# A change to a kernel

A Trainium2 kernel in raw Bass. Each change is traced through the code before it is run; then its result is given, and at the end why.

## The inputs

From the reference program:

~~~python
D_MODEL = 1024
BATCH = 1
SEQ = 512
DEPTH = 1
CTX_LEN = 256
GRID_W = 64
A_HEADS = 4
A_DK = 128
A_DV = 128
A_KW = A_HEADS * A_DK
A_VW = A_HEADS * A_DV
A_CHUNK = 64
B_WIDTH = 512
HYENA_ORDER = 2
HYENA_SHORT = 3
HYENA_EMB = 33
HYENA_BANDS = (HYENA_EMB - 1) // 2
HYENA_FFN = 64
HYENA_FAST_DECAY = 0.3
HYENA_SLOW_DECAY = 1.5
HYENA_TARGET = 1e-2
HYENA_SHIFT = 0.05
HYENA_L1_EPS = 1e-6
D_FF = 2816
N_MOD = 9
RMS_EPS = 1e-6
COL_V = 0
COL_FFW = COL_V + A_VW
COL_FBW = COL_FFW + A_KW
COL_Q = COL_FBW + A_KW
COL_G = COL_Q + A_KW
COL_HY = COL_G + A_VW
COL_MERGE = COL_HY + 3 * B_WIDTH
IN_COLS = COL_MERGE + 2 * D_MODEL
DEPTH_2 = 2
D_MIX = D_MODEL
HEAD_DIM = 64
CONV_CH = D_MIX // 4
CONV_K = 3
ATT_HEADS = D_MIX // 2 // HEAD_DIM
ATT_KV_HEADS = 2
ATT_GROUP = ATT_HEADS // ATT_KV_HEADS
WINDOW = 128
BLOCK = 128
GLA_HEADS = D_MIX // 4 // HEAD_DIM
GLA_DK = HEAD_DIM
GLA_DV = HEAD_DIM
GLA_RANK = 16
GLA_NORMALIZER = 16.0
GLA_CHUNK = 32
N_MOD_2 = 6
ROPE_BASE = 10000.0
def setup_inputs(seed=0):
    out = dict(first_inputs(seed))
    for name, value in second_inputs(seed + 1).items():
        if name != "x":
            out[name + "_2"] = value
    return out
def setup_inputs(seed=0):
    import zlib
    import numpy as np
    out = dict(_drawn_inputs(seed))
    spreads = {}
    factors = {'ctx': 8.0,
     'c_ctx': 8.0,
     'mod_b': 2.809,
     'hgrn_lb_logits': 8.0,
     'hyena_conv_b': 6.863,
     'hyena_freq1': 5.181,
     'hyena_freq2': 7.065,
     'b_mod_2': 2.707,
     'norm1_g_2': 3.669,
     'norm2_g_2': 18.112,
     'attn_sink_2': 64.0,
     'gla_gate_b_2': 5.022,
     'gla_norm_g_2': 37.866,
     'final_norm_g_2': 21.373}
    for name, (base, spread) in spreads.items():
        noise = np.random.default_rng([zlib.crc32(name.encode()), seed]).standard_normal(out[name].shape)
        drawn = base * np.exp(spread * noise) if base else spread * noise
        out[name] = __import__('jax').numpy.asarray(drawn.astype(out[name].dtype))
    for name, factor in factors.items():
        out[name] = (out[name] * factor).astype(out[name].dtype)
    return out
~~~

## The kernel

This version passes the check below. Parts that the changes do not touch are left out, as marked.

~~~python
import itertools
from contextlib import ExitStack
from contextlib import contextmanager
import numpy as np
import concourse.bass as bass
from concourse import mybir
ALU = mybir.AluOpType
ACT = mybir.ActivationFunctionType
AX = mybir.AxisListType
F32 = mybir.dt.float32
F32R = mybir.dt.float32r
U8 = mybir.dt.uint8
I32 = mybir.dt.int32
P = 128
D = 1024
KC = D // P
NX = 512
# ... lines 18 to 21 left out
ALLCH = NT // CH
F_THIRDS = (8, 8, 6)
DFF = sum(F_THIRDS) * P
# ... lines 25 to 31 left out
HD = 64
# ... lines 33 to 38 left out
VEC_AT = {}
# ... lines 40 to 44 left out
class Tally:
# ... lines 46 to 48 left out
    def now(self, name, more=0, share=1):
        base = self.n.get(name, 0) // share + more
        per = self.per.get(name, 0) // share
        return self.i * per + base if self.i is not None and per else base
    def passed(self, name, count=1):
        self.n[name] = self.n.get(name, 0) + count
    def next(self, name, count=1):
        self.passed(name, count)
        return self.now(name)
    @contextmanager
    def turns(self, i, turns, **per):
        before = dict(self.n)
        self.i, self.per = i, per
        yield
        for name in set(self.n) | set(per):
            grew = self.n.get(name, 0) - before.get(name, 0)
            per_turn = per.get(name, 0)
            assert grew == per_turn, (name, grew, per_turn)
            self.n[name] = self.n.get(name, 0) + grew * (turns - 1)
# ... lines 68 to 71 left out
    def place(self, kind, back=0):
        return (self.n.get(kind, 0) - back) % 2
    def free(self, kind, back=0):
        return self.read(kind, back, 1)
    def read(self, kind, back=1, more=2):
        base = (self.n.get(kind, 0) - back) // 2 + more
        per = self.per.get(kind, 0) // 2
        return self.i * per + base if self.i is not None and per else base
def memory_map():
# ... lines 81 to 86 left out
    for name, words in (
        ("ident", P), ("ones", P), ("blk", 2), ("rot", P), ("reset", NT), ("masks", 2 * 8 * HD // 4),
# ... lines 89 to 96 left out
def build(nc, ins, out):
    A = memory_map()
    base = (nc.sbuf_base + 31) // 32 * 32
    arena_words = (nc.sbuf_usable_end - base) // 4 - A["arena"]
    with ExitStack() as ctx:
# ... lines 102 to 110 left out
        ident, ones, rot = (fixed(n, [P]) for n in ("ident", "ones", "rot"))
        blk = fixed("blk", [2])
        reset = fixed("reset", [NT])
        masks = fixed("masks", [2, 8, HD], U8)
# ... lines 115 to 180 left out
        def unit_space(tag, w, toks, nsub):
            r = {}
            for name, shape in (("lf", [NT]), ("cum", [NT]), ("eq", [NT]), ("ek", [NT]), ("ktok", [NT]),
                                ("S", [6, P])):
                r[name] = arena(f"{tag}_{name}", shape, w)
# ... lines 186 to 204 left out
        masks32 = arena("masks32", [2, 8, HD], 15360, I32)
# ... lines 206 to 227 left out
        avt = arena("avt", [ALLCH, P], 12288 + 5 * NT)
        araw = arena("araw", [2, NT], 2 * NT)
        rope = arena("rope", [2, NX], 4 * NT)
        arot = arena("arot", [NX], 10 * NT)
        sl = at("sl", [2, 648], A["xx_hi"])
        pr = at("pr", [2, 648], A["xx_hi"] + 2 * 648)
        pT = at("pT", [4, 640], A["xx_hi"] + 4 * 648)
        ao = at("ao", [2, NT], A["xx_hi"] + 4 * 648 + 4 * 640)
        rsum = at("rsum", [2, 2], A["xx_hi"] + 4 * 648 + 4 * 640 + 2 * NT)
        ps = ctx.enter_context(nc.psum_tensor("ps", [P, 4, 1024], F32))
        cb_wide = ps[:, 0:2, :]
        def gslot(s):
            return ps[:, s, :]
        def in_two(ap):
            return ap.rearrange("p (b t) -> p b t", b=2)
        def gparts(s, with_ctx):
            return in_two(gslot(s))[:, :, 0:NT // 2] if with_ctx else gslot(s)[:, 0:NX]
# ... lines 245 to 253 left out
        def vec(name, i=0, n=1):
            a, _ = VEC_AT[name]
            return vecs[:, a + i:a + i + n]
        def semaphore(name):
            return ctx.enter_context(nc.semaphore(name))
# ... lines 259 to 262 left out
        dve_step = semaphore("dve_step")
# ... lines 264 to 333 left out
        rope_landed = semaphore("rope_landed")
        rope_done = semaphore("rope_done")
        exp_ready = semaphore("exp_ready")
        late_turned = semaphore("late_turned")
        inv_sums = semaphore("inv_sums")
# ... lines 339 to 344 stand in the diff
        landed = [semaphore(f"landed{s}") for s in range(RAW)]
        mod_landed = [semaphore(f"mod_landed{s}") for s in range(2)]
        slot_free = [semaphore(f"slot_free{s}") for s in range(2)]
        misc_free = [semaphore(f"misc_free{s}") for s in range(2)]
        p_clear, s_clear, s_step = semaphore("p_clear"), semaphore("s_clear"), semaphore("s_step")
        own_ready = semaphore("own_ready")
        k_stored = [semaphore(f"k_stored{s}") for s in range(5)]
        def tile_slot(tally):
            return tally.n.get("tile_used", 0) % RING
        def pe_tile(pe, tally, groups, order=None, half_done=None):
# ... lines 355 to 357 left out
            for gi, blocks in enumerate(groups):
                slot = tally.take("group")
                pe.wait_ge(slot_free[slot], tally.free("group", 1))
                for bi, (j, spans) in enumerate(blocks):
# ... lines 362 to 364 left out
                    for pi, (w, part) in enumerate(((w_hi, 0), (w_hi, 1), (w_lo, 0))):
                        for rhs, col, n in spans:
                            last = pe.matmul(gslot(slot)[:, col:col + n], w, rhs[part],
# ... lines 368 to 373 left out
        def pe_pair(pe, tally, steps, spans, order):
            s = tile_slot(tally)
            slots, frees = [], []
            for _ in range(2):
                slots.append(tally.take("group"))
                frees.append(tally.free("group", 1))
            for k, t in itertools.product(range(steps), range(2)):
# ... lines 381 to 387 left out
                for pi, (w, part) in enumerate(((w_hi, 0), (w_lo, 0), (w_hi, 1))):
                    if t == 0 and part == 1:
                        pe.wait_ge(order[0], order[1] + k + 1)
                    for rhs, col, n in spans(k):
                        last = pe.matmul(gslot(slots[t])[:, col:col + n], w, rhs[part],
# ... lines 393 to 396 left out
        def pe_x_step(pe, tally, k, with_ctx):
# ... lines 398 to 403 left out
            for pi, (w, part) in enumerate(((w_hi, 0), (w_hi, 1), (w_lo, 0))):
                for rhs, col, n in x_spans(k, with_ctx):
                    last = pe.matmul(gslot(slot)[:, col:col + n], w, rhs[part],
# ... lines 407 to 434 left out
        def pe_x_tiles(pe, tally, count, with_ctx, order=None, spans=x_spans):
            for n in range(count):
                pe_tile(pe, tally, [[(k, spans(k, with_ctx)) for k in range(KC)]], order if n == 0 else None)
        def split_tile(act, tally):
# ... lines 439 to 447 left out
            act.activation(wr_hi[:, s, :], raw[:, s % RAW, :], ACT.Copy).then_inc(tile_hi, 1)
            act.wait_ge(tile_hi, tally.next("tile_hi"))
        def dve_low_tile(dve, tally):
# ... lines 451 to 453 left out
            s = tally.n.get("tile_hi", 0) % RING
            dve.wait_ge(tile_hi, tally.next("tile_hi"))
            dve.tensor_tensor(wr_lo[:, s, :], raw[:, s % RAW, :], wr_hi[:, s, :], ALU.subtract).then_inc(tile_lo, 1)
        def act_proj(act, tally, dst, n, func=ACT.Copy, done=None):
# ... lines 458 to 461 left out
            for pi, (o, a, b) in enumerate(pieces):
                ins = act.activation(o, gslot(slot)[:, a:b], func)
# ... lines 464 to 470 left out
        def skip_tiles(tally, tiles, groups=None):
# ... lines 472 to 480 left out
        def dve_mod_tile(dve, tally, j, vectors, product):
            place = tally.place("mod_used")
            want = 16 * (tally.n.get("mod_used", 0) // 2 + 1 - NFREQ)
# ... lines 484 to 498 left out
        def dve_mod_bias(dve, tally, bias, m, vectors):
            dve.tensor_tensor(mods[:, bass.ds(m, 4), 0:vectors], modacc[:, :, 0:vectors],
                              vecs[:, bass.ds(m + bias, 4)].unsqueeze(2).broadcast_to([P, 4, vectors]), ALU.add
# ... lines 502 to 515 left out
        def pe_spread(pe, tally, first, n, groups=1):
# ... lines 517 to 519 left out
            for c in range(n // P):
                for half in range(groups):
                    k = 2 * (first + c) + half
                    f = slice(half * HD, (half + 1) * HD) if groups == 2 else slice(0, P)
                    last = pe.matmul(m[f, c * P:(c + 1) * P], inv[:, k:k + 1].broadcast_to([P, P // groups]),
                                     ident[:, :], start=True, stop=True)
            last.then_inc(misc_done, 1)
            tally.passed("misc_done")
        def pe_square_sums(pe, tally, squares, n, step=(ssq_step, "ssq_step"), ready=(sq_ready, "sq_ready")):
# ... lines 529 to 594 left out
        def norm_out(part, m, ffn):
            if ffn:
                return xa[part][:, m, :, 0:NX // 2], xa[part][:, m, :, NX // 2:NT // 2]
            return in_two(xx[part][:, m, :]), in_two(xc[part][:, m, :])
        def act_norm(act, tally, with_ctx, shift=0, final=False, both=False, ffn=False):
# ... lines 600 to 663 left out
        def dve_norm(dve, tally, with_ctx, shift=0, scale=0, gain=None, final=None, both=False, before=None, ffn=False):
            n = NT if with_ctx else NX
            if final is None:
# ... lines 667 to 669 left out
                if gain is not None:
                    dve.tensor_tensor(scv[:, :, :], scv[:, :, :],
                                      gain.unsqueeze(2).broadcast_to([P, KC, 2]), ALU.mult).then_inc(dve_step, 1)
# ... lines 673 to 733 left out
        def pe_ffn(pe, tally, with_ctx):
            x_before = tally.n.get("x_ready", 0)
            tally.passed("x_ready", KC)
            for third, F in enumerate(F_THIRDS):
# ... lines 738 to 740 left out
                turns = F // 2 - (third == 0)
                with pe.Fori(0, turns) as i, tally.turns(i, turns, tile_used=4, group=4):
                    pe_x_tiles(pe, tally, 4, with_ctx, spans=xa_spans)
                before = tally.n.get("hid_ready", 0)
                tally.passed("hid_ready", F)
                with pe.Fori(0, 2) as i, tally.turns(i, 2, tile_used=4, group=4):
# ... lines 747 to 749 left out
        def act_ffn(act, tally, with_ctx, both=False):
            n = NT if with_ctx else NX
            for third, F in enumerate(F_THIRDS):
                with act.Fori(0, F // 2) as i, tally.turns(i, F // 2, tile_used=4, group=4, tile_hi=4, hhi_ready=2):
                    for q in range(2):
# ... lines 755 to 764 left out
                        act.activation(hid[0][:, bass.ds(i * 2 + q, 1), 0:n], ff_raw[:, q:q + 1, 0:n],
                                       ACT.Copy).then_inc(hhi_ready, 1)
# ... lines 767 to 781 left out
                else:
                    with act.Fori(0, 2) as i, tally.turns(i, 2, tile_used=4, group=4, tile_hi=4):
# ... lines 784 to 786 left out
        def dve_ffn(dve, tally, with_ctx, gate, factor, plan=None, both=False):
# ... lines 788 to 791 left out
            for third, F in enumerate(F_THIRDS):
                vectors = loops[2 * third]
                with dve.Fori(0, F // 2) as i, tally.turns(i, F // 2, tile_used=4, group=4, hhi_ready=2, hid_ready=2, tile_hi=4,
# ... lines 795 to 845 left out
                else:
                    with dve.Fori(0, 2) as i, tally.turns(i, 2, tile_used=4, group=4, mod_used=4 if vectors else 0,
# ... lines 848 to 853 left out
        def dve_residual(dve, tally, slot, m, with_ctx, before=H, wide=False, last=False):
            for v, (a, b) in enumerate(((0, NX), (NX, NT))[:2 if with_ctx else 1]):
# ... lines 856 to 858 left out
                if wide:
                    stream = H[:, bass.ds(m, 1), a:b].rearrange("p o (b t) -> p o b t", b=2)
                    ins = dve.scalar_tensor_tensor(out=stream, in0=in_two(gslot(slot))[:, :, a // 2:b // 2].unsqueeze(1),
                                                   scalar=hgv[:, bass.ds(m, 1), v], in1=stream,
                                                   op0=ALU.mult, op1=ALU.add)
                else:
                    ins = dve.scalar_tensor_tensor(out=H[:, bass.ds(m, 1), a:b], in0=gslot(slot)[:, a:b].unsqueeze(1),
# ... lines 866 to 884 left out
        def pe_unit_head(pe, tally, U):
# ... lines 886 to 889 left out
            for c in range(ALLCH):
                last = pe.transpose(m[:, c * P:(c + 1) * P], U["ek"][:, c * CH:(c + 1) * CH], ident[:, :])
# ... lines 892 to 894 left out
        def pe_unit(pe, tally, U, q, k, vt, nsub, toks, ktok_ready, ahead, head):
# ... lines 896 to 916 left out
            for li in range(len(LEVELS)):
# ... lines 918 to 923 left out
                per = HD // LEVELS[li]
                for c in range(nch):
                    for j in range(nsub):
                        r = slice(j * HD, (j + 1) * HD) if nsub == 2 else slice(0, P)
                        last = pe.matmul(m[:, j * NX + c * HD:j * NX + (c + 1) * HD], Z[r, c * CH:(c + 1) * CH],
# ... lines 929 to 938 left out
            for c in range(nch):
                cc = slice(c * CH, (c + 1) * CH)
                at_order = order.index(c)
                for j in range(nsub):
                    f = slice(j * HD, (j + 1) * HD) if nsub == 2 else slice(0, P)
# ... lines 944 to 951 left out
        def pe_gated_unit(pe, tally, U, vt, toks, ktok_ready, between, head, gate):
# ... lines 953 to 964 left out
            for li in range(len(LEVELS)):
# ... lines 966 to 971 left out
                per = HD // LEVELS[li]
                for c in range(nch):
                    for j in range(2):
                        r = slice(j * HD, (j + 1) * HD)
                        last = pe.matmul(m[:, j * NX + c * HD:j * NX + (c + 1) * HD], Z[r, c * CH:(c + 1) * CH],
# ... lines 977 to 984 left out
            for c in range(nch):
                cc = slice(c * CH, (c + 1) * CH)
                at_order = order.index(c)
                for j in range(2):
                    f = slice(j * HD, (j + 1) * HD)
# ... lines 990 to 1016 left out
        def act_unit_head(act, tally, U, toks, scale):
# ... lines 1018 to 1021 left out
            act.activation(U["ktok"][:, :], mslot(ms)[:, 0:NT], ACT.Copy).then_inc(misc_free[ms], 1)
# ... lines 1023 to 1034 left out
        def act_gated_unit(act, tally, U, toks, scale, clear, between):
# ... lines 1036 to 1038 left out
            for h in range(2):
                f = slice(h * HD, (h + 1) * HD)
                ins = act.activation(U["S"][f, 1:6, f], src[f, :, f], ACT.Copy)
# ... lines 1042 to 1058 left out
        def act_gated_head(act, tally, U, toks, scale):
# ... lines 1060 to 1063 left out
            act.activation(U["ktok"][:, :], mslot(ms)[:, 0:NT], ACT.Copy).then_inc(misc_free[ms], 1)
            act.wait_ge(misc_free[ms], tally.read("misc_done"))
        def act_put(act, tally, U, li, nsub, toks, ms, done, read):
            b, bw, nch = LEVELS[li], U["bw"], toks // CH
            act.wait_ge(misc_done, done)
            for n in range(HD // b):
# ... lines 1070 to 1072 left out
                src = mslot(ms).rearrange("p (j c t) -> p j c t", j=2, t=HD)[keys, 0:nsub, 0:nch, n * b:(n + 1) * b]
                ins = act.activation(dst, src, ACT.Copy)
                if n < HD // b - 1:
# ... lines 1076 to 1079 left out
        def dve_cum(dve, tally, U):
            bw = U["bw"]
            cum, lf = U["cum"][:, :], U["lf"][:, :]
            if not bw:
                dve.tensor_tensor_scan(cum, reset[:, :], lf, 0.0, ALU.mult, ALU.add).then_inc(dve_step, 1)
                dve.wait_ge(dve_step, tally.next("dve_step"))
                last = chunks(cum)[:, :, CH - 1:CH].broadcast_to([P, ALLCH, CH])
                dve.tensor_tensor(chunks(U["ek"][:, :]), last, chunks(cum), ALU.subtract).then_inc(decay_in, 1)
                dve.wait_ge(decay_in, tally.next("decay_in"))
            else:
# ... lines 1090 to 1094 left out
                total = chunks(fwd)[:, :, CH - 1:CH].broadcast_to([P, ALLCH, CH])
                dve.tensor_tensor(chunks(cum), total, chunks(U["ek"][:, :]), ALU.subtract).then_inc(decay_in, 1)
                dve.wait_ge(decay_in, tally.next("decay_in"))
        def dve_seam(dve, tally, U, li, toks):
# ... lines 1099 to 1103 left out
            a = a.unsqueeze(2).broadcast_to([P, n, 2, b])
# ... lines 1105 to 1114 left out
        def dve_unit(dve, tally, U, q, k, nsub, toks, oacc, ahead, head, clear=False):
# ... lines 1116 to 1129 left out
            def put(li):
# ... lines 1131 to 1141 left out
                dve.copy_predicated(dst, mk.broadcast_to([P, nsub, nch, HD // b, b]), src).then_inc(misc_free[ms], 1)
                dve.wait_ge(misc_free[ms], tally.read("misc_done"))
            if nsub == 1:
                ms = tally.take("misc_done")
                dve.wait_ge(misc_done, tally.now("misc_done"))
                dve.tensor_tensor(chunks(U["P"][:, 0, 0:toks]), chunks(mslot(ms)[:, 0:toks]),
                                  ident[:, :].unsqueeze(1).broadcast_to([P, nch, CH]), ALU.mult
# ... lines 1149 to 1158 left out
            for n_, c in enumerate(order[:5]):
                src = add[:, c * P:(c + 1) * P]
                if nsub == 2:
                    src = U["Z"][:, 1, c * P:(c + 1) * P]
                    dve.tensor_tensor(halves(src, HD), halves(add[:, c * P:(c + 1) * P], HD),
                                      blk[:, :].unsqueeze(1).unsqueeze(3).broadcast_to([P, 1, 2, HD]), ALU.mult).then_inc(dve_step, 1)
# ... lines 1165 to 1169 left out
                    ins = dve.scalar_tensor_tensor(out=dst, in0=U["S"][:, n_, :], scalar=U["dec"][:, c:c + 1], in1=src,
                                                   op0=ALU.mult, op1=ALU.add)
# ... lines 1172 to 1215 left out
        def dve_gated_unit(dve, tally, U, q, k, toks, clear, gate, between):
# ... lines 1217 to 1219 left out
            def put(li):
# ... lines 1221 to 1231 left out
                dve.copy_predicated(dst, mk.broadcast_to([P, 2, nch, HD // b, b]), src).then_inc(misc_free[ms], 1)
# ... lines 1233 to 1245 left out
                dve.scalar_tensor_tensor(out=U["S"][:, n_ + 2, :], in0=U["S"][:, n_ + 1, :], scalar=U["dec"][:, c:c + 1],
                                         in1=U["S"][:, n_ + 2, :], op0=ALU.mult, op1=ALU.add).then_inc(s_step, 1)
# ... lines 1248 to 1269 left out
        def act_head_norm(act, tally, count, n, width, squares, oacc, gates, out_pair, first, before, between):
# ... lines 1271 to 1277 left out
            for h in range(count):
                ms = tally.take("misc_done")
                act.wait_ge(misc_free[ms], tally.read("misc_done"))
                act.activation(out_pair[0][:, first + h, 0:n], gates[:, h, 0:n], ACT.Copy).then_inc(ohi_ready, 1)
# ... lines 1282 to 1317 left out
        def pe_filter_rows(pe, o, t):
            m = pe_filter_slot(pe, f"h{o}{t}")
            for h in range(2):
                f = slice(h * HD, (h + 1) * HD)
# ... lines 1322 to 1340 left out
        def pe_filters(pe, tally):
            m = pe_filter_slot(pe, "z1")
            for h in range(2):
                last = pe.matmul(m[h * HD:(h + 1) * HD, 0:NX], fw1[:, :], fz[:, h * NX:(h + 1) * NX],
# ... lines 1345 to 1348 left out
            for h in range(2):
                f = slice(h * HD, (h + 1) * HD)
# ... lines 1351 to 1377 left out
        def act_filters(act, tally):
# ... lines 1379 to 1395 left out
            def first_rows(o):
                act.wait_ge(folded_ready[o], 2)
                act.activation(folded[o][0:1, 0, 1, 0, :], ed[0][0:1, 1, 1, :], ACT.Copy).then_inc(row_ready, 1)
                act.activation(folded[o][0:1, 1, 1, 0, :], ed[0][0:1, 1, 0, :], ACT.Copy).then_inc(row_ready, 1)
            def split(s):
                act.wait_ge(landed[s % RAW], 16 * (s // RAW + 1))
                act.activation(wr_hi[:, s, :], raw[:, s % RAW, :], ACT.Copy).then_inc(tile_hi, 1)
# ... lines 1403 to 1409 left out
            def freq(o, c):
# ... lines 1411 to 1417 left out
                if c == 0:
                    if stores[4]:
                        act.wait_ge(k_stored[4], stores[4])
                    act.activation(fst[:, 4, :], src, ACT.Copy).then_inc(act_step, 1)
                    act.wait_ge(act_step, tally.next("act_step"))
                if c == 4:
                    act.activation(fst[0:1, 4, :], src[0:1, :], ACT.Copy).then_inc(act_step, 1)
                    act.wait_ge(act_step, tally.next("act_step"))
                act.activation(st, src, ACT.Copy).then_inc(freed, 1)
                act.wait_ge(freed, read)
                if c == 4:
                    act.activation(fst[0:1, 0, :], fzero[0:1, :], ACT.Copy).then_inc(act_step, 1)
# ... lines 1430 to 1470 left out
        def pool_filters(pool):
            pool.memset(ssq_first[:, :], 0.0).then_inc(ssq_step, 1)
            def pairs(q):
# ... lines 1474 to 1491 left out
            def positions(m):
                place = (pos_row[:, m, :].unsqueeze(2) if m < 4 else pos_col[:, m - 4, :].unsqueeze(1))
                grid = H[:, m, 0:NX].rearrange("p (r c) -> p r c", c=64)
                nc.gpsimd.tensor_tensor(grid, grid, place.broadcast_to([P, 8, 64]), ALU.add).then_inc(pos_ready, 1)
            pairs(0)
            fold(0)
            pairs(1)
            fold(1)
            pairs(2)
            fold(2)
            pairs(3)
# ... lines 1503 to 1518 left out
        def dve_filters(dve, tally):
# ... lines 1520 to 1522 left out
            def argument(layer):
# ... lines 1524 to 1535 left out
                for part in (TWO_PI_HI, 2 * np.pi - TWO_PI_HI):
                    dve.scalar_tensor_tensor(out=x, in0=fk[:, :], scalar=-float(part), in1=x,
# ... lines 1538 to 1570 left out
            def finish():
                n = 2 * NFREQ
                dve.tensor_tensor(mods[:, 0:n, :], early_acc[:, :, :],
                                  vecs[:, bias:bias + n].unsqueeze(2).broadcast_to([P, n, 2]), ALU.add
# ... lines 1575 to 1613 left out
        def pe_values(pe, tally, count, vt, order=None):
            pe_pair(pe, tally, KC, lambda k: x_spans(k, True), order)
            for h in range(1, count + 1):
                if 1 < h < count:
                    pe_x_tiles(pe, tally, 1, True)
                if h:
# ... lines 1620 to 1624 left out
                    for c in range(ALLCH):
                        last = pe.transpose(m[:, c * P:(c + 1) * P], vt[:, (h - 1) % 2, c * P:(c + 1) * P],
                                            ident[:, :])
                    last.then_inc(misc_done, 1)
                    tally.passed("misc_done")
        def act_values(act, tally, count, vt):
            m0 = tally.n.get("misc_done", 0)
# ... lines 1632 to 1670 left out
        def act_gates(act, tally):
            def high(h):
                act.wait_ge(gated, tally.next("gated"))
                act.activation(oab[0][:, h, :], g1s[:, h, :], ACT.Copy).then_inc(ohi_ready, 1)
# ... lines 1675 to 1681 left out
        def act_forget(act, tally, u):
# ... lines 1683 to 1685 left out
            act.activation(unit(u1, u, 4)["lf"][:, :], gslot(slot)[:, 0:NT], ACT.Sigmoid).then_inc(slot_free[slot], 1)
# ... lines 1687 to 1746 left out
        def dve_hgrn(dve, tally):
# ... lines 1748 to 1760 left out
            for _ in range(4):
# ... lines 1762 to 1794 left out
            for _ in range(2):
# ... lines 1796 to 1835 left out
        def pe_hyena(pe, tally):
            pe.wait_ge(dft_landed, 32)
            for g in range(4):
                for o in range(2):
# ... lines 1840 to 1843 left out
                    for t in range(4):
                        last = pe.transpose(m[:, t * P:(t + 1) * P], hfold[:, t // 2, t % 2 * P:(t % 2 + 1) * P],
                                            ident[:, :])
# ... lines 1847 to 1875 left out
        def act_hyena(act, tally):
# ... lines 1877 to 1883 left out
            for g in range(4):
# ... lines 1885 to 1891 left out
                act.activation(oab[0][:, 4 + g, :], hvs[g % 2][:, 0, :], ACT.Copy).then_inc(ohi_ready, 1)
# ... lines 1893 to 1986 left out
        def pe_merge(pe, tally):
# ... lines 1988 to 1990 left out
            with pe.Fori(0, 2) as i, tally.turns(i, 2, tile_used=4, group=8):
# ... lines 1992 to 1994 left out
            before = tally.n.get("y_ready", 0)
            tally.passed("y_ready", KC)
            with pe.Fori(0, 2) as i, tally.turns(i, 2, tile_used=4, group=4):
                for q in range(4):
                    pe_tile(pe, tally, [[(k, spans(yy, k)) for k in range(KC)]], (y_ready, before) if q == 0 else None)
        def act_merge(act, tally):
            act.preload_act_table_set(LOG_EXP)
            for m in range(KC):
# ... lines 2003 to 2005 left out
                act.activation(yy[0][:, m, :], gate_at(2 * m), ACT.Copy).then_inc(yhi_ready, 1)
# ... lines 2007 to 2012 left out
        def dve_merge(dve, tally):
# ... lines 2014 to 2018 left out
            for m in range(KC):
                a, b = gate_at(2 * m), gate_at(2 * m + 1)
                tally.passed("tile_used")
                for half, t in enumerate((a, b)):
# ... lines 2023 to 2027 left out
                    dve.tensor_tensor(t, gslot(slot)[:, 0:NX], t, ALU.mult).then_inc(slot_free[slot], 1)
# ... lines 2029 to 2064 left out
        def pe_gla(pe, tally, toks):
# ... lines 2066 to 2073 left out
            for k in range(KC):
                for pi, (w, part) in enumerate(((0, 0), (0, 1), (1, 0))):
                    for rhs, col, n in x_spans(k, True):
                        last = pe.matmul(m[0:32, col:col + n], lrs[w][:, k, :], rhs[part],
# ... lines 2078 to 2104 left out
        def act_gla(act, tally, layer, toks):
# ... lines 2106 to 2110 left out
            act.activation(lrs[0][:, :, :], lrw[:, :, :], ACT.Copy).then_inc(lrw_hi, 1)
# ... lines 2112 to 2114 left out
            for t in range(2):
# ... lines 2116 to 2118 left out
                act.activation(gq[:, t, :], gslot(slot)[:, 0:NT], ACT.Copy, scale=HD ** -0.5
# ... lines 2120 to 2167 left out
            def load_rope():
                act.dma_start(rope[:, :, :], ins["rope"]).then_inc(rope_landed, 16)
                act.preload_act_table_set(LOG_EXP)
                act_proj(act, tally, araw[:, 0, 0:toks], toks)
            def first_queries():
                act_proj(act, tally, araw[:, 1, 0:toks], toks)
            act_head_norm(act, tally, 2, toks, HD, hsq2, oacc2, gg, mo, 6, load_rope, first_queries)
        def dve_gla(dve, tally, layer, toks):
# ... lines 2176 to 2209 left out
            dve.tensor_copy(blkf[:, :].rearrange("p (h f) -> p h f", h=2),
                            blk[:, :].unsqueeze(2).broadcast_to([P, 2, HD])).then_inc(dve_step, 1)
# ... lines 2212 to 2261 left out
        def act_conv2(act, tally, layer, toks):
            for t in range(2):
                act.activation(mo[0][:, t, 0:toks], hx[:, 4 + t, 0:toks], ACT.Copy).then_inc(ohi_ready, 1)
# ... lines 2265 to 2296 left out
        def att_items(toks):
            return [(c, s, qb) for c in range(4) for qb in range(toks // P) for s in range(2)]
        def key_parts(qb):
            ctx = [4, 5]
            if qb >= XCH:
                return [(ctx, 512)], 0
            if qb == XCH - 1:
                return [(ctx, 256), ([qb - 1, qb], 512)], 0
            local = [b for b in (qb - 1, qb, qb + 1) if b >= 0]
            return [(local, 512 - len(local) * P), (ctx, 512)], 5 - len(local)
        def key_blocks(qb):
            return [b for blocks, _ in key_parts(qb)[0] for b in blocks]
        def pe_rope(pe, tally, src, back):
            pe.wait_ge(slot_free[tally.place("group", back)], tally.read("group", back))
            place = tally.place("misc_done")
            pe.wait_ge(misc_free[place], tally.free("misc_done"))
# ... lines 2313 to 2321 stand in the diff
            pe.wait_ge(slot_free[tally.place("group", 3)], tally.read("group", 3))
            place = tally.place("misc_done")
            pe.wait_ge(misc_free[place], tally.free("misc_done"))
            m = mslot(place)
            for c in range(ALLCH):
                last = pe.transpose(m[:, c * P:(c + 1) * P], hx[:, 7, c * P:(c + 1) * P], ident[:, :])
# ... lines 2328 to 2330 left out
            for c in range(2):
                pe_rope(pe, tally, araw[:, c, :], 3 - c)
            for k in range(KC):
                if k == 4:
                    pe_rope(pe, tally, araw[:, 0, :], 1)
                pe_x_step(pe, tally, k, with_ctx)
# ... lines 2337 to 2345 stand in the diff
                    pe.wait_ge(rope_done, rotated + c)
                places = []
                for _ in range(2):
                    places.append(tally.place("misc_done"))
                    pe.wait_ge(misc_free[places[-1]], tally.free("misc_done"))
                    tally.passed("misc_done")
                parts = key_parts(qb)[0]
                for blocks, col in parts:
                    n = len(blocks) * P
                    for s, place in enumerate(places):
                        r = slice(s * HD, (s + 1) * HD)
                        last = pe.matmul(mslot(place)[:, col:col + n], aq[r, c, qb * P:(qb + 1) * P],
                                         akx[r, blocks[0] * P:blocks[0] * P + n], start=True, stop=True)
                        if blocks is parts[-1][0]:
                            last.then_inc(misc_done, 1)
# ... lines 2361 to 2402 stand in the diff
                turn(2 * p)
# ... lines 2404 to 2410 stand in the diff
            act.wait_ge(rope_done, tally.next("rope_done"))
            for c in range(2):
                act.wait_ge(rope_done, tally.next("rope_done"))
                act_proj(act, tally, araw[:, c, 0:toks], toks)
            tally.passed("misc_done", 3)
# ... lines 2416 to 2422 stand in the diff
                c, s, qb = items[i]
                h = c + 4 * s
                w, total = 6 + 8 * (i % 2), 40 + i % 4
                ms = tally.take("misc_done")
                act.wait_ge(misc_free[ms], tally.read("misc_done"))
                n = len(key_blocks(qb)) * P
                act.activation(pr[:, i % 2, 0:n + 1], sl[:, i % 2, 0:n + 1], ACT.Exp, bias=small[:, w + 1:w + 2],
# ... lines 2430 to 2438 stand in the diff
                act.activation(mo[0][:, 2 + c, 0:toks], ao[:, c % 2, 0:toks], ACT.Copy).then_inc(ohi_ready, 1)
                act.wait_ge(ohi_ready, tally.next("ohi_ready"))
            for i in range(len(items)):
                expo(i)
                if i:
# ... lines 2444 to 2446 left out
            copy(len(items) - 1)
            leave(3)
            tally.passed("ao_ready", len(items) // 2)
        def dve_attention(dve, tally, layer, toks):
            skip_tiles(tally, 2)
            dve.wait_ge(rope_landed, 16 * (layer + 1))
            def rotate(dst, src, n, back=1):
# ... lines 2454 to 2456 left out
                dve.tensor_tensor(arot[:, 0:NX], mslot(ms)[:, 0:NX], rope[:, 1, :], ALU.mult
                    ).then_inc(misc_free[ms], 1)
                dve.wait_ge(misc_free[ms], tally.read("misc_done"))
                rotated(dst, src, n)
            def rotated(dst, src, n):
                dve.tensor_tensor(dst[:, 0:NX], src[:, 0:NX], rope[:, 0, :], ALU.mult).then_inc(dve_step, 1)
                dve.wait_ge(dve_step, tally.next("dve_step"))
                ins = dve.tensor_tensor(dst[:, 0:NX], dst[:, 0:NX], arot[:, 0:NX], ALU.add)
# ... lines 2465 to 2468 left out
                ins.then_inc(rope_done, 1)
                dve.wait_ge(rope_done, tally.next("rope_done"))
# ... lines 2471 to 2473 left out
            dve.tensor_copy(avt[:, :, :], mslot(ms)[:, 0:NT].rearrange("p (c f) -> p c f", f=P)
                ).then_inc(misc_free[ms], 1)
            dve.wait_ge(misc_free[ms], tally.read("misc_done"))
            for c in range(3):
                if c >= 2:
                    skip_tiles(tally, 1)
                rotate(aq[:, c, :], araw[:, c % 2, :], toks, 2 if c == 0 else 1)
            skip_tiles(tally, 1)
            dve.tensor_scalar(mx[:, :, 2], vec("sink", 8 * layer, 8), -1.0, None, ALU.mult
                ).then_inc(dve_step, 1)
            dve.wait_ge(dve_step, tally.next("dve_step"))
# ... lines 2485 to 2495 stand in the diff
                w = 6 + 8 * (i % 2)
                if i >= 2:
                    dve.wait_ge(exp_ready, tally.next("exp_ready"))
                ms = tally.take("misc_done")
                dve.wait_ge(misc_done, tally.now("misc_done"))
                parts, mask = key_parts(qb)
                n = len(key_blocks(qb)) * P
                sink = mx[:, c + 4 * s, 2:3]
                if qb == 0:
                    dve.tensor_copy(sl[:, i % 2, 0:1], sink).then_inc(dve_step, 1)
                    dve.wait_ge(dve_step, tally.next("dve_step"))
                dve.tensor_tensor_reduce(out=sl[:, i % 2, 1:1 + n], in0=mslot(ms)[:, parts[0][1]:parts[0][1] + n],
                                         in1=amask[:, mask * P:mask * P + n], scale=-ATT_SCALE,
# ... lines 2509 to 2514 stand in the diff
                total = 40 + 2 * (p % 2)
                dve.reciprocal(rsum[:, p % 2, :], small[:, total:total + 2]).then_inc(inv_sums, 1)
# ... lines 2517 to 2528 stand in the diff
                dve.tensor_tensor(mo[1][:, 2 + c, 0:toks], ao[:, c % 2, 0:toks], mo[0][:, 2 + c, 0:toks],
                                  ALU.subtract).then_inc(mix_ready, 1)
                dve.wait_ge(mix_ready, tally.next("mix_ready"))
            top(0)
            top(1)
            for p in range(pairs):
                if p + 1 < pairs:
                    top(2 * p + 2)
                    top(2 * p + 3)
                invert(p)
                if p == 0:
# ... lines 2540 to 2545 stand in the diff
            leave(3)
        def pe_out2(pe, tally, with_ctx):
            mixed = mix_ready, tally.n["mix_ready"] - 4
            tally.passed("mix_ready", 4)
            blocks = [(k, wide_spans(mo, k, with_ctx)) for k in (0, 1, 6, 7, 2, 3, 4, 5)]
            with pe.Fori(0, 2) as i, tally.turns(i, 2, tile_used=4, group=4):
# ... lines 2552 to 2585 left out
        tables = [(ident[:, :], ins["ident"]), (blk[:, :], ins["blk"]), (rot[:, :], ins["rot"]),
                  (reset[:, :], ins["reset"]), (amask[:, :], ins["amask"])]
        @block.sync
        def _(sp):
# ... lines 2590 to 2622 left out
            for turns, mods_too, free in TURNS:
                if free:
                    sp.wait_ge(cb_free, free)
                with sp.Fori(turn, turn + turns) as i:
# ... lines 2627 to 2637 left out
                turn += turns
                mod_at += RING * turns if mods_too else 0
# ... lines 2640 to 2647 left out
        def _(pool):
# ... lines 2649 to 2657 left out
        def _(pe):
# ... lines 2659 to 2690 left out
        def _(act):
# ... lines 2692 to 2730 left out
        def _(dve):
# ... lines 2732 to 2802 left out
ATT_SCALE = HD ** -0.5
# ... lines 2804 to 2822 left out
def _tables():
    t = {}
    eye = np.eye(P, dtype=np.float32)
    t["ident"], t["ones"] = eye, np.ones((P, P), np.float32)
    idx = np.arange(P)
    t["blk"] = (idx[:, None] // HD == np.arange(2)[None, :]).astype(np.float32)
# ... lines 2829 to 2834 left out
    t["rot"] = r
    t["reset"] = np.broadcast_to((np.arange(NT) % CH != 0).astype(np.float32), (P, NT)).copy()
    mk = np.zeros((P, 2, 8, HD), np.int32)
# ... lines 2838 to 2875 left out
    S = -np.sin(a)
# ... lines 2877 to 2921 left out
    h = idx % HD
    pos = np.where((h // 32 == 0)[:, None], row[None], col[None])
    an = pos * inv_freq[h % 16][:, None]
    t["rope"] = np.stack([np.cos(an), np.sin(an)], 1).astype(np.float32)
# ... lines 2926 to 2928 left out
def kernel(**inputs):
    import concourse.bacc as _bacc
    from concourse.bass_utils import run_bass_kernel_spmd as _run
    x = {k: np.asarray(v) for k, v in inputs.items()}
# ... lines 2933 to 2943 left out
    for u, n in enumerate(HY_TILES):
        s += [hyt[sum(HY_TILES[:u]):sum(HY_TILES[:u]) + n], f[u + 2:u + 3]]
# ... lines 2946 to 2948 left out
    heads = np.concatenate([np.concatenate([np.arange(c * HD, (c + 1) * HD), np.arange((c + 4) * HD, (c + 5) * HD)])
                            for c in range(4)])
    for layer in range(2):
        wi = x["w_in_2"][layer]
        ci, cb, cc = wi[:, 0:256], wi[:, 256:512], wi[:, 512:768]
        aq_, ak_, av_ = wi[:, 768:1280][:, heads], wi[:, 1280:1408], wi[:, 1408:1536]
# ... lines 2955 to 2957 left out
        s += [_tiles(np.concatenate([wo[:256], wo[256:768][heads], wo[768:]], 0))]
# ... lines 2959 to 2984 left out
    put("sink", np.broadcast_to(x["attn_sink_2"].reshape(1, 16), (P, 16)))
# ... lines 2986 to 2990 left out
    arrays["cb"] = np.stack([np.broadcast_to(np.stack([x[a].reshape(D), x[b].reshape(D)]), (P, 2, D))
# ... lines 2992 to 2998 left out
    arrays = {k: np.ascontiguousarray(v) for k, v in arrays.items()}
    nc = _bacc.Bacc("TRN2", target_bir_lowering=False, num_devices=1)
    aps = {}
    for name, a in arrays.items():
# ... lines 3003 to 3005 left out
    r = _run(nc, [{f"in_{k}": v for k, v in arrays.items()}], core_ids=[0])
    y = r.results[0]["out_t"]
    return y.reshape(1, D, NX).transpose(0, 2, 1)
~~~

## The check

Each version is built for the chip and then run in the instruction-level simulator with its race detector on. The run must end, and the outputs must be finite and agree with the reference within bounds. A version can fail by a data race, a semaphore race, a deadlock, NaN or inf, wrong values, a read of memory that it has not written, or a refusal by the build. The simulator fills memory that was never written with NaN and refuses most reads of bytes that still belong to an earlier tile. The race detector takes semaphore waits and drains, with what follows from them, as order. Queue order serves between TensorE's matmuls and transposes, except in the row-tile case below; on another engine it does not order a compute instruction's write after an earlier compute instruction's read, whatever the distance. It also counts as data races, when nothing orders them, two engines on one PSUM bank and 32-partition quadrant, reads included; two matmuls from different row tiles of one tiling mode into one bank and quadrant; and two Pool instructions in which different Q7 cores both read or both write the same 16 partitions, the cores being counted from each operand's start partition. A wait on an engine's compute instruction covers its earlier compute instructions. Most reads of SBUF or PSUM bytes last written under another tensor's name are refused, padding included.

## Change 1, to the kernel above

~~~diff
--- before.py
+++ after.py
@@ -339,6 +339,8 @@
         ao_ready = semaphore("ao_ready")
         pt_done = semaphore("pt_done")
         pt_ready = semaphore("pt_ready")
+        fifth_done, fifth_ready = semaphore("fifth_done"), semaphore("fifth_ready")
+        late_read = semaphore("late_read")
         ao_done = semaphore("ao_done")
         final_ready = semaphore("final_ready")
         out_landed = semaphore("out_landed")
@@ -2313,9 +2315,11 @@
             m = mslot(place)
             pe.matmul(m[:, 0:NX], rot[:, :], src[:, 0:NX], start=True, stop=True).then_inc(misc_done, 1)
             tally.passed("misc_done")
-        def att_slots(tally):
+        def fifths_to(items, p):
+            return sum(len(key_blocks(qb)) > 4 for _, _, qb in items[0:2 * p:2])
+        def att_banks(tally):
             t = tally.place("group")
-            return gslot(t), gslot(1 - t)
+            return (gslot(t)[:, 0:NX], gslot(1 - t)[:, 0:NX]), gslot(t)[:, NX:2 * NX], gslot(1 - t)[:, NX:2 * NX]
         def pe_attention(pe, tally, toks):
             with_ctx = toks == NT
             pe_rope(pe, tally, hx[:, 6, :], 4)
@@ -2337,9 +2341,10 @@
             rotated = tally.n.get("rope_done", 0) + 2
             tally.passed("rope_done", 5)
             items = att_items(toks)
+            pairs = len(items) // 2
             scaled = tally.n.get("ao_ready", 0)
-            tally.passed("ao_ready", len(items) // 2)
-            turns, heads = att_slots(tally)
+            tally.passed("ao_ready", pairs)
+            turns, fifth, heads = att_banks(tally)
             def scores(p):
                 c, _, qb = items[2 * p]
                 if qb == 0:
@@ -2361,42 +2366,51 @@
             def late_rope():
                 back = tally.place("group", 1)
                 pe.wait_ge(slot_free[back], tally.read("group", 1))
-                pe.matmul(heads[:, NX:2 * NX], rot[:, :], araw[:, 1, 0:NX], start=True, stop=True
+                pe.matmul(heads, rot[:, :], araw[:, 1, 0:NX], start=True, stop=True
                           ).then_inc(late_turned, 1)
+            copied, fifths = tally.n.get("pt_ready", 0), tally.n.get("fifth_ready", 0)
+            tally.passed("pt_ready", len(items))
+            tally.passed("fifth_ready", fifths_to(items, pairs))
             def turn(i):
                 n = len(key_blocks(items[i][2]))
                 pe.wait_ge(exp_ready, tally.next("exp_ready"))
-                if i >= 1:
-                    pe.wait_ge(pt_ready, tally.next("pt_ready"))
-                for b in range(n):
-                    last = pe.transpose(turns[:, b * P:(b + 1) * P], pr[:, i % 2, 1 + b * P:1 + (b + 1) * P],
+                if i >= 2:
+                    pe.wait_ge(pt_ready, copied + i - 1)
+                if n > 4:
+                    if fifths_to(items, i // 2):
+                        pe.wait_ge(fifth_ready, fifths + fifths_to(items, i // 2))
+                    pe.transpose(fifth[:, i % 2 * P:(i % 2 + 1) * P], pr[:, i % 2, 1 + 4 * P:1 + 5 * P],
+                                 ident[:, :]).then_inc(fifth_done, 1)
+                for b in range(min(n, 4)):
+                    last = pe.transpose(turns[i % 2][:, b * P:(b + 1) * P], pr[:, i % 2, 1 + b * P:1 + (b + 1) * P],
                                         ident[:, :])
                 last.then_inc(pt_done, 1)
                 tally.passed("pt_done")
             def values(p):
                 qb = items[2 * p][2]
-                bank = heads[:, p % 2 * NX:(p % 2 + 1) * NX]
                 pe.wait_ge(inv_sums, tally.next("inv_sums"))
-                if p == 1:
-                    pe.wait_ge(rope_done, rotated + 3)
-                if p >= 2:
-                    pe.wait_ge(ao_ready, scaled + p - 1)
+                pe.wait_ge(pt_ready, copied + 2 * p + 2)
+                if p == 0:
+                    pe.wait_ge(late_read, tally.next("late_read"))
+                else:
+                    pe.wait_ge(ao_ready, scaled + p)
+                if fifths_to(items, p + 1):
+                    pe.wait_ge(fifth_ready, fifths + fifths_to(items, p + 1))
                 for s in range(2):
-                    pe.matmul(bank[s * HD:(s + 1) * HD, P:2 * P], rsum[:, p % 2, s:s + 1].broadcast_to([P, HD]), ident[:, :],
+                    pe.matmul(heads[s * HD:(s + 1) * HD, P:2 * P], rsum[:, p % 2, s:s + 1].broadcast_to([P, HD]), ident[:, :],
                               start=True, stop=True,
                               skip_group_check=True)
                 keys = key_blocks(qb)
                 for n, kc in enumerate(keys):
                     for s in range(2):
                         f = slice(s * HD, (s + 1) * HD)
-                        last = pe.matmul(bank[f, 0:P], avt[:, kc, f], pT[:, (2 * p + s) % 4, n * P:(n + 1) * P],
+                        last = pe.matmul(heads[f, 0:P], avt[:, kc, f], pT[:, (2 * p + s) % 4, n * P:(n + 1) * P],
                                          start=(n == 0), stop=(n == len(keys) - 1), skip_group_check=True)
                 last.then_inc(ao_done, 1)
                 tally.passed("ao_done")
             pe.wait_ge(mix_ready, tally.next("mix_ready", 4))
             scores(0)
             late_rope()
-            pairs = len(items) // 2
             for p in range(pairs):
                 if p + 1 < pairs:
                     scores(p + 1)
@@ -2404,7 +2418,6 @@
                 if p:
                     values(p - 1)
                 turn(2 * p + 1)
-            pe.wait_ge(pt_ready, tally.next("pt_ready"))
             values(pairs - 1)
         def act_attention(act, tally, layer, toks):
             tally.passed("misc_done", 2)
@@ -2416,7 +2429,7 @@
             items = att_items(toks)
             tally.passed("rope_done", 2)
             act.dma_start(H[:, :, 0:toks], h2_kept[:, :, 0:toks]).then_inc(h2_back, 16)
-            turns, _ = att_slots(tally)
+            turns, _, _ = att_banks(tally)
             per = len(items) // 4
             scaled = tally.n.get("ao_ready", 0)
             def expo(i):
@@ -2430,9 +2443,9 @@
                                scale=-1.0, accum_out=small[:, total:total + 1]).then_inc(exp_ready, 1)
                 act.wait_ge(exp_ready, tally.next("exp_ready"))
             def copy(i):
-                n = len(key_blocks(items[i][2]))
+                n = min(len(key_blocks(items[i][2])), 4)
                 act.wait_ge(pt_done, tally.next("pt_done"))
-                act.activation(pT[:, i % 4, 0:n * P], turns[:, 0:n * P], ACT.Copy).then_inc(pt_ready, 1)
+                act.activation(pT[:, i % 4, 0:n * P], turns[i % 2][:, 0:n * P], ACT.Copy).then_inc(pt_ready, 1)
                 act.wait_ge(pt_ready, tally.next("pt_ready"))
             def leave(c):
                 act.wait_ge(ao_ready, scaled + (c + 1) * per // 2)
@@ -2485,11 +2498,11 @@
             items = att_items(toks)
             per = len(items) // 4
             pairs = len(items) // 2
-            _, heads = att_slots(tally)
+            _, fifth, heads = att_banks(tally)
             def late_rotate():
                 dve.wait_ge(late_turned, layer + 1)
-                dve.tensor_tensor(arot[:, 0:NX], heads[:, NX:2 * NX], rope[:, 1, :], ALU.mult).then_inc(dve_step, 1)
-                dve.wait_ge(dve_step, tally.next("dve_step"))
+                dve.tensor_tensor(arot[:, 0:NX], heads, rope[:, 1, :], ALU.mult).then_inc(late_read, 1)
+                dve.wait_ge(late_read, layer + 1)
                 rotated(aq[:, 3, :], araw[:, 1, :], toks)
             def top(i):
                 c, s, qb = items[i]
@@ -2509,6 +2522,12 @@
                                          scalar=sink, op0=ALU.add, op1=ALU.min,
                                          accum_out=small[:, w + 1:w + 2]).then_inc(misc_free[ms], 1)
                 dve.wait_ge(misc_free[ms], tally.read("misc_done"))
+            def copy_fifths(p):
+                if len(key_blocks(items[2 * p][2])) > 4:
+                    dve.wait_ge(fifth_done, tally.next("fifth_done", 2))
+                    dve.tensor_copy(pT[:, 2 * p % 4:2 * p % 4 + 2, 4 * P:5 * P],
+                                    fifth[:, 0:2 * P].rearrange("p (s t) -> p s t", s=2)).then_inc(fifth_ready, 1)
+                    dve.wait_ge(fifth_ready, tally.next("fifth_ready"))
             def invert(p):
                 if p == pairs - 1:
                     dve.wait_ge(exp_ready, tally.next("exp_ready", 2))
@@ -2517,12 +2536,11 @@
                 dve.wait_ge(inv_sums, tally.next("inv_sums"))
             def scale(p):
                 c, _, qb = items[2 * p]
-                bank = heads[:, p % 2 * NX:(p % 2 + 1) * NX]
                 dve.wait_ge(ao_done, tally.next("ao_done"))
                 part = ao[:, c % 2, qb * P:(qb + 1) * P]
-                dve.tensor_copy(part, bank[:, P:2 * P]).then_inc(dve_step, 1)
+                dve.tensor_copy(part, heads[:, P:2 * P]).then_inc(dve_step, 1)
                 dve.wait_ge(dve_step, tally.next("dve_step"))
-                dve.tensor_tensor(part, bank[:, 0:P], part, ALU.mult).then_inc(ao_ready, 1)
+                dve.tensor_tensor(part, heads[:, 0:P], part, ALU.mult).then_inc(ao_ready, 1)
                 dve.wait_ge(ao_ready, tally.next("ao_ready"))
             def leave(c):
                 dve.wait_ge(ohi_ready, tally.next("ohi_ready"))
@@ -2540,6 +2558,7 @@
                     late_rotate()
                 else:
                     scale(p - 1)
+                copy_fifths(p)
                 if p > 2 and (p - 1) % (per // 2) == 0:
                     leave((p - 1) // (per // 2) - 1)
             scale(pairs - 1)
~~~

### Trace

1. The hunks, in order.
   - New semaphores `fifth_done`, `fifth_ready`, `late_read`.
   - `att_slots` becomes `att_banks`; `fifths_to` counts five-block pairs.
   - `pairs` moves up in `pe_attention`.
   - `late_rope` writes one-bank `heads`.
   - `turn` splits into `fifth` plus `turns[i % 2]`, with absolute `pt_ready` counts.
   - `values` uses one `heads` bank, with waits on `pt_ready`, `late_read`, `ao_ready`, `fifth_ready`; its `rope_done` wait goes.
   - The trailing `pt_ready` wait goes.
   - Act `copy` moves at most 4 blocks from `turns[i % 2]`.
   - DVE `late_rotate` signals `late_read`.
   - New `copy_fifths` writes `pT[..., 4P:5P]`; `scale` reads the single `heads`.

2. Banks. `ps` is [P, 4, 1024] fp32, so each slot has two 2 KiB banks. With t = `place("group")`: `turns[0]` is slot t bank 0, `turns[1]` slot 1-t bank 0, `fifth` slot t bank 1, `heads` slot 1-t bank 1. These are four distinct banks. All three engines call `att_banks` where they called `att_slots`, so t agrees among them as before.

3. Block counts. `key_parts` gives qb=0: 2+2=4, qb=1 and qb=2: 3+2=5, qb=3: 4, qb>=4: 2. For 768 tokens there are 48 items and 24 pairs, and `fifths_to(items, 24)` = 8; for 512 tokens there are 16 pairs, also with 8. `items[0:2*p:2]` covers exactly pairs 0..p-1. DVE increments `fifth_ready` once per such pair, which agrees with PE's `passed`. `pt_ready` advances once per item on both sides.

4. First use of the banks: are earlier readers done? `late_rope` waits `slot_free[back]` with back = 1-t, before `heads` and before turn(1) writes `turns[1]`. For slot t, `pe_rope(pe, tally, araw[:, 0, :], 1)` inside the k loop waits for the previous group's read. The take line inside `pe_x_step` is left out. The previous `turns` covered both banks of slot t from the same point, so turn(0) and the later first `fifth` write ask no earlier release. The accumulation marks do not matter here, since transposes and the `start=True` matmuls overwrite.

5. Reuse of `turns`. turn(2) waits `copied + 1`, which is copy(0); turn(3) waits `copied + 2`, copy(1); a middle turn(10) waits copy(8). Act therefore never reads the bank PE writes. Act may read `turns[0]` while PE writes `turns[1]`; the Trainium skill's PSUM page says different banks run clean.

6. Reuse of `fifth`. In pair 1, turn(2) and turn(3) have `fifths_to(items, 1)` = 0 and need no wait. DVE waits `fifth_done` 2, so both writes are complete. turn(4) waits `fifth_ready` 1; turn(5) too, and DVE reads pair 2 only at `fifth_done` 4. Pair 5 (c=1, qb=1 at 512 tokens) waits 2. No PE write meets the DVE read in that bank.

7. Does anything overwrite `pr` while the fifth transpose reads it? That transpose comes before the 4 whose last increments `pt_done`. A wait on that increment covers the earlier PE instruction, so the wait in copy(i-2), which already protected `pr`, covers it. Source columns are 513:641 of 648.

8. `pT` write by DVE. `2 * p % 4` is 0 or 2, so the slices are 0:2 and 2:4; columns 512:640 end at the tensor's 640. The input [P, 256] splits to [P, 2, 128], the same shape, and a VectorE fp32 read of PSUM is legal. Old readers of these rows are values(p-2); turn(2p+1) follows values(p-1) on PE, so `fifth_done` covers them. Act writes columns 0:512, disjoint. The earlier names on these bytes, `xx_hi` and `xx_lo`, are read by PE x steps before the turns. A later Act overwrite is ordered by `leave(3)`, whose `ao_ready` wait covers earlier DVE instructions.

9. `values` reads. values(0) waits `copied + 2`, so copy(0) and copy(1) are in. values(1) waits `copied + 4` and `fifth_ready` 1, so block n=4 is present under the name `pT`. values(2) waits 2. The last waits all copies and all 8 fifths. In key order, pT block 4 matches `keys[4]`, the second context block.

10. `heads` reuse. values(0) waits `late_read`, which the DVE multiply increments after reading `heads`; the counts are 1, then 2 for layer 1, matching `layer + 1`. values(p) for p>=1 waits `scaled + p`, so scale(p-1) has finished both reads. The reciprocal spread sits at columns 128:256 and the values at 0:128; the later start clears only bits over finished data. The two s streams use different quadrants and the same K=128 rows.

11. Is the dropped `rotated + 3` wait still needed? It guarded the late rotation's bank, now covered by `late_read`. `scores` for c=3 at qb=0 still waits `rotated + c`, the fifth `rope_done`. `arot` is read after DVE's own `late_read` wait.

12. Deadlock, iteration 1. PE: scores(2), turn(2), values(0), turn(3). DVE: top(4), top(5), invert(1), scale(0), copy_fifths(1). values(0) needs copy(1), for which Act needs turn(1) and, by its loop, expo(2), fed by top(2). scale(0) follows. turn(3) needs expo(3) and copy(1), both available. Then copy_fifths(1) runs and releases turn(4), which follows scores(3) needing only top(4), top(5). In general copy_fifths(p) needs turn(2p+1), which needs values(p-1), scale(p-2), copy(2p-1) and expo(2p+1), all independent of DVE's blocked position.

13. Can `leave` close a cycle? Act's condition lines are left out. Its leave(c) needs scale(q-1) with q=(c+1)*per/2, reached in DVE iteration q before copy_fifths(q). Pair q-1 is qb 3 or 5 and pair q is qb 0, none with a fifth, so the requirement on Act's progress is as earlier: copy(2q-1) before values(q-1). DVE leave(0) at p=5 at 512 tokens follows copy_fifths(5), which needs turn(11); Act's leave does not wait on DVE's.

14. Exit to `pe_out2`. Its first group takes slot t and starts with blocks 0, 1, 6, 7, whose inputs are not attention's. Are `turns[0]` and `fifth` drained? values(last) waited all `pt_ready` and all `fifth_ready`, so yes; this also replaces the removed trailing wait. Slot 1-t is taken by the second group, after the first tile's mixed inputs from `leave(3)`, which follows the final scale; `turns[1]` was drained by `pt_ready`.

15. Weighing. No name is left unset, and three extra semaphores are a small growth. Each new wait has one in-order incrementing engine, so no semaphore race appears. The riskiest new access is DVE's `copy_fifths` read of `fifth` against PE's next fifth transpose; `pe.wait_ge(fifth_ready, fifths + fifths_to(items, i // 2))` closes it. The forecast is a pass, with residual risk in the left-out `leave` placement and slot bookkeeping.

Verdict before the run: it passes the check (chance of passing: 88 in 100).

### Result

The version passed the check. It also gave the right result on a Trainium2 chip.

## Why change 1 passed

A near version failed with a data race:

~~~text
RaceCondition: Single-core race (core 0)
WRITE(pr_188) without proper synchronization with prior op READ(pr_188) which is PE instruction #8982, but this WRITE is only synchronized with PE instructions through #8981.
Prior Instruction I-7938 :  PE Matmult wait:S[fifth_ready]>=0 out=[dt.float32@ps_set+512:[[4096, 128], [1, 128]]] in=[dt.float32@ident_49_set:[[128, 128], [1, 128]], dt.float32@pr_188_set+513:[[1296, 128], [1, 128]]] start_tensor_calc=True stop_tensor_calc=True is_transpose=True tile_size=(128, 128) tile_position=(0, 0)  update:S[fifth_done]++1
[cut]
~~~

From that version to this one:

~~~diff
--- before.py
+++ after.py
@@ -2377,4 +2377,9 @@
                 if i >= 2:
                     pe.wait_ge(pt_ready, copied + i - 1)
+                if n > 4:
+                    if fifths_to(items, i // 2):
+                        pe.wait_ge(fifth_ready, fifths + fifths_to(items, i // 2))
+                    pe.transpose(fifth[:, i % 2 * P:(i % 2 + 1) * P], pr[:, i % 2, 1 + 4 * P:1 + 5 * P],
+                                 ident[:, :]).then_inc(fifth_done, 1)
                 for b in range(min(n, 4)):
                     last = pe.transpose(turns[i % 2][:, b * P:(b + 1) * P], pr[:, i % 2, 1 + b * P:1 + (b + 1) * P],
@@ -2382,8 +2387,4 @@
                 last.then_inc(pt_done, 1)
                 tally.passed("pt_done")
-                if n > 4:
-                    pe.wait_ge(fifth_ready, fifths + fifths_to(items, i // 2))
-                    pe.transpose(fifth[:, i % 2 * P:(i % 2 + 1) * P], pr[:, i % 2, 1 + 4 * P:1 + 5 * P],
-                                 ident[:, :]).then_inc(fifth_done, 1)
             def values(p):
                 qb = items[2 * p][2]
@@ -2394,5 +2395,6 @@
                 else:
                     pe.wait_ge(ao_ready, scaled + p)
-                pe.wait_ge(fifth_ready, fifths + fifths_to(items, p + 1))
+                if fifths_to(items, p + 1):
+                    pe.wait_ge(fifth_ready, fifths + fifths_to(items, p + 1))
                 for s in range(2):
                     pe.matmul(heads[s * HD:(s + 1) * HD, P:2 * P], rsum[:, p % 2, s:s + 1].broadcast_to([P, HD]), ident[:, :],
~~~

The change could most easily break at the reuse of `pr`. Item i's exponential writes `pr[:, i % 2, ...]`, so item i+2 overwrites what turn(i) read. On Act, `expo(i+2)` runs after `copy(i)`, whose `act.wait_ge(pt_done, tally.next("pt_done"))` is the order against PE. That wait covers only the matmul that carries `last.then_inc(pt_done, 1)` and those before it.

The passing version issues the fifth transpose, with `.then_inc(fifth_done, 1)`, ahead of the four block transposes, so `pt_done` covers its read. `fifth_done` is waited on by DVE, not by Act before the next exponential.

The near version issued the fifth transpose after that increment. Its message names a read of `pr` at offset 513 (block 4) by PE #8982, updating `fifth_done`, while the write was synchronized only through #8981. #8981 is likely the last block transpose, and the unprinted writer is likely the exponential two items later.

The deciding rule, that a wait on an engine's compute instruction covers its earlier compute instructions, is stated in the check, and that it does not cover its later ones is shown in the message.

The bank rules hold too: `turns[0]`, `turns[1]`, `fifth` and `heads` are four banks, and `fifth_ready`, `pt_ready`, `late_read` and `ao_ready` guard their reuse.

The trace in hindsight. The forecast was right. Step 7 decided it: the fifth transpose "comes before the 4 whose last increments `pt_done`", so the wait in copy(i-2) protects `pr`. That is the order whose reversal failed in the near version. The recount agrees: 24 or 16 pairs, 8 with five blocks, columns 513:641 of 648, `pT` ending at 640. Step 15 ranked the reuse of `fifth` as riskiest, while the near run broke on `pr`. Steps 4, 13 and 14 rested partly on left-out lines (the group take, Act's `leave` condition, the `pe_out2` waits); the pass on simulator and chip settles those doubts for this version.

To carry over. When a group of TensorE reads of one buffer is split across two completion semaphores, check that the semaphore the buffer's next writer waits on is incremented by the last read of it in queue order, or by a later compute instruction of TensorE.
